# A change to a kernel

A Trainium2 kernel in raw Bass. Each change is traced through the code before it is run; then its result is given, and at the end why.

## The inputs

From the reference program:

~~~python
D_MODEL = 1024
BATCH = 1
SEQ = 256
DEPTH = 2
N_MIXERS = 2
EPS = 1e-6
GLA_HEADS = 4
GLA_DK = D_MODEL // 2 // GLA_HEADS
GLA_DV = D_MODEL // GLA_HEADS
GLA_GATE_RANK = 16
GLA_GATE_NORM = 16.0
GLA_CHUNK = 64
GLA_IN = 2 * GLA_HEADS * GLA_DK + 2 * GLA_HEADS * GLA_DV + GLA_GATE_RANK
MOBA_HEADS = 8
MOBA_HD = D_MODEL // MOBA_HEADS
MOBA_BLOCK = 256
MOBA_TOPK = 3
MOBA_QCHUNK = 64
MOBA_IN = 3 * MOBA_HEADS * MOBA_HD
ROPE_THETA = 10000.0
D_FF = 4 * D_MODEL
N_GLA_LAYERS = (DEPTH + 1) // 2
N_MOBA_LAYERS = DEPTH // 2
kernel_name = "hybrid_gla_moba_adaln_trunk"
_drawn_inputs = setup_inputs
def setup_inputs(seed: int = 0) -> dict:
    key = jax.random.key(seed)
    ks = jax.random.split(key, 20)
    D = D_MODEL
    nrm = lambda k, shape, fan_in: jax.random.normal(k, shape, jnp.float32) * (fan_in ** -0.5)
    x = jax.random.normal(ks[0], (BATCH, SEQ, D), jnp.float32)
    c = jax.random.normal(ks[1], (BATCH, D), jnp.float32)
    positions = jnp.broadcast_to(jnp.arange(SEQ, dtype=jnp.int32), (BATCH, SEQ))
    return {
        "x": x,
        "c": c,
        "positions": positions,
        "ada_w": nrm(ks[2], (DEPTH, D, 6 * D), D),
        "ada_b": 0.01 * jax.random.normal(ks[3], (DEPTH, 6 * D), jnp.float32),
        "norm_mix_g": 1.0 + 0.05 * jax.random.normal(ks[4], (DEPTH, D), jnp.float32),
        "norm_mlp_g": 1.0 + 0.05 * jax.random.normal(ks[5], (DEPTH, D), jnp.float32),
        "gla_w_in": nrm(ks[6], (N_GLA_LAYERS, D, GLA_IN), D),
        "gla_w_gate_up": nrm(ks[7], (N_GLA_LAYERS, GLA_GATE_RANK, GLA_HEADS * GLA_DK), GLA_GATE_RANK),
        "gla_b_gate": 0.01 * jax.random.normal(ks[8], (N_GLA_LAYERS, GLA_HEADS * GLA_DK), jnp.float32),
        "gla_onorm_g": 1.0 + 0.05 * jax.random.normal(ks[9], (N_GLA_LAYERS, GLA_DV), jnp.float32),
        "gla_w_out": nrm(ks[10], (N_GLA_LAYERS, GLA_HEADS * GLA_DV, D), GLA_HEADS * GLA_DV),
        "moba_w_in": nrm(ks[11], (N_MOBA_LAYERS, D, MOBA_IN), D),
        "moba_q_norm_g": 1.0 + 0.05 * jax.random.normal(ks[12], (N_MOBA_LAYERS, MOBA_HD), jnp.float32),
        "moba_k_norm_g": 1.0 + 0.05 * jax.random.normal(ks[13], (N_MOBA_LAYERS, MOBA_HD), jnp.float32),
        "moba_w_out": nrm(ks[14], (N_MOBA_LAYERS, MOBA_HEADS * MOBA_HD, D), MOBA_HEADS * MOBA_HD),
        "mlp_w1": nrm(ks[15], (DEPTH, D, D_FF), D),
        "mlp_w2": nrm(ks[16], (DEPTH, D_FF, D), D_FF),
    }
def setup_inputs(seed=0):
    import zlib
    import numpy as np
    out = dict(_drawn_inputs(seed))
    spreads = {}
    factors = {'gla_b_gate': 8.0, 'moba_q_norm_g': 8.0, 'moba_k_norm_g': 8.0}
    for name, (base, spread) in spreads.items():
        noise = np.random.default_rng([zlib.crc32(name.encode()), seed]).standard_normal(out[name].shape)
        drawn = base * np.exp(spread * noise) if base else spread * noise
        out[name] = __import__('jax').numpy.asarray(drawn.astype(out[name].dtype))
    for name, factor in factors.items():
        out[name] = (out[name] * factor).astype(out[name].dtype)
    return out
~~~

## The kernel

This version passes the check below. Parts that the changes do not touch are left out, as marked.

~~~python
from contextlib import ExitStack
import concourse.bass as bass
from concourse import mybir
F32 = mybir.dt.float32
F32R = mybir.dt.float32r
I32 = mybir.dt.int32
ALU = mybir.AluOpType
ACT = mybir.ActivationFunctionType
X_AXIS = mybir.AxisListType.X
P = 128
TB = 2
COLS = 512
# ... lines 13 to 21 left out
def trunk_kernel(nc, x_d, c_d, pos_d, ada_w, ada_b, mix_g, mlp_g, gla_in, gla_up, gla_bg, gla_og,
# ... lines 23 to 47 left out
    with ctx:
# ... lines 49 to 137 left out
        ps = ctx.enter_context(nc.psum_tensor("ps", [P, 8, COLS], F32))
# ... lines 139 to 158 left out
        ada_pe = sem("ada_pe")
# ... lines 160 to 170 left out
        xT_ok, hA_ok, hD_ok = sem("xT_ok"), sem("hA_ok"), sem("hD_ok")
        ahi_ok, a_ok = sem("ahi_ok"), sem("a_ok")
        in_out = sem("in_out")
        relu_ok, tr_ok, sq_ok, mhi_ok, m_ok = (sem("relu_ok"), sem("tr_ok"), sem("sq_ok"),
                                               sem("mhi_ok"), sem("m_ok"))
        y_ok = sem("y_ok")
        dve_step, act_step = sem("dve_step"), sem("act_step")
        oT_ok = sem("oT_ok")
        z_p, kT_p, qT_p, kt_p, att_p, u_p, o_p, glr_p = (sem("z_p"), sem("kT_p"), sem("qT_p"), sem("kt_p"),
                                                         sem("att_p"), sem("u_p"), sem("o_p"), sem("glr_p"))
        glr_ok, z_ok, ez_ok, G_ok, eG_ok, kd_ok, qd_ok = (sem("glr_ok"), sem("z_ok"), sem("ez_ok"), sem("G_ok"),
                                                          sem("eG_ok"), sem("kd_ok"), sem("qd_ok"))
        kt_ok, zero_ok, att_ok, st_ok, oss_ok, or0_ok = (sem("kt_ok"), sem("zero_ok"), sem("att_ok"), sem("st_ok"),
                                                         sem("oss_ok"), sem("or0_ok"))
        on_ok, ot_ok, za_ok = sem("on_ok"), sem("ot_ok"), sem("za_ok")
        tok_used, tab_ok = sem("tok_used"), sem("tab_ok")
        bss_ok, br0_ok, rot_ok, rT_p, rT_ok = (sem("bss_ok"), sem("br0_ok"), sem("rot_ok"), sem("rT_p"),
                                               sem("rT_ok"))
        s_p, mx_ok, ex_ok, pn_ok, pT_p, pT_ok = (sem("s_p"), sem("mx_ok"), sem("ex_ok"), sem("pn_ok"),
                                                 sem("pT_p"), sem("pT_ok"))
        C_MIX, C_MLP = 0, DEPTH * KC
        C_BG = C_MLP + DEPTH * KC
        C_AB = C_BG + GH
        N_ROWS = C_AB + DEPTH * 4 * KC
        N_VEC = 3 + 2 * DEPTH
        ADA_FIRST = ADA_PE
        SETS_SILU_SIN, SETS_LN_EXP = "silu_and_others", "natural_log_exp_and_others"
        def ada_turn(b):
            return b // 2 - 2
        SCORES_AT = [(4, 1), (4, 2), (4, 3), (5, 0), (5, 1), (5, 2), (5, 3), (6, 0)]
        PROBS_AT = [(4, 3), (5, 0), (5, 1), (5, 2), (5, 3), (6, 0), (6, 1), (6, 2)]
        VALUES_AT = [(5, 1), (5, 1), (5, 2), (5, 3), (6, 1), (6, 1), (6, 2), (6, 3)]
        N_PAIRS = [0, 4, 12, 20]
        N_PAIRS_ADA = 10
        A_NORM, A_OUT = [0, 8, 16, 28], [4, 24]
        def tile(tb):
            return slice(tb * P, (tb + 1) * P)
        def acc_slot(b):
            return (b + 4) % ADA_ACC
        def acc_of(b):
            return late_acc[:, b - 18] if 18 <= b < 22 else ada_acc[:, acc_slot(b)]
        def pair_of(b):
            two = late_acc[:, b - 18:b - 16] if 18 <= b < 22 else ada_acc[:, acc_slot(b):acc_slot(b) + 2]
            return two.rearrange("p a n -> p (a n)")
        def in_bank(n, tb):
            return 4 + 2 * (n % 2) + tb
        def y_bank(mlp, half, tb):
            return 4 + 2 * tb + half if mlp else 2 * half + tb
        def turn_after(at):
            return (at[0] + (at[1] + 1) // 4, (at[1] + 1) % 4)
        def prob_bank(h):
            return 1 if h < 5 else 5
        def norm_bank(v):
            return 4 if v % 2 else 0
        def ss_done(i, half):
            return i + 1 if i < TB else TB + 2 * (i - TB) + half + 1
        def x_done(v, tb, half):
            return 4 * (v - 1) + (2 * half + tb if v == 1 else 2 * tb + half) + 1
        def chunk_at(v, k):
            return norm_bank(v) + 2 * (k // 4) + k % 2, ((k % 4) // 2) * SEQ
        block = ctx.enter_context(nc.Block())
        def ada_pair(s):
            return ada_raw[:, s % 2].rearrange("p (k a) n -> p k (a n)", k=2)
        def ada_part(b, half):
            l, n = b // 12, b % 12
            src = ada_w[l, half * 4 * P:(half + 1) * 4 * P, n * COLS:(n + 1) * COLS]
            return src.rearrange("(k p) n -> p k n", p=P)
        @block.gpsimd
        def _(pool):
            def vec(at, n, src):
                nc.gpsimd.dma_start(rows[at:at + n, :], src).then_inc(vec_in, 16)
            nc.gpsimd.dma_start(pos_i[:, :], pos_d[0, :].rearrange("(b p) -> b p", p=P)).then_inc(pos_in, 16)
            vec(C_MIX, DEPTH * KC, mix_g.rearrange("l (k p) -> (l k) p", p=P))
            vec(C_MLP, DEPTH * KC, mlp_g.rearrange("l (k p) -> (l k) p", p=P))
            vec(C_BG, GH, gla_bg[0, :].rearrange("(k p) -> k p", p=P))
            for l in range(DEPTH):
                for s in range(2):
                    vec(C_AB + (2 * l + s) * 2 * KC, 2 * KC,
                        ada_b[l, 3 * s * D:(3 * s + 2) * D].rearrange("(k p) -> k p", p=P))
            nc.gpsimd.memset(glr_w[:, :, :], 0.0).then_inc(pool_set, 1)
# ... lines 251 to 257 stand in the diff
                                    ).then_inc(glr_in, 16)
            for k in range(4):
                nc.gpsimd.dma_start(glr_up[32 * k:32 * k + RANK, :], gla_up[0]).then_inc(glr_in, 16)
            def load(s):
                b, q = 4 + 2 * (s // 4), s % 4
                l, n = b // 12, b % 12
                src = ada_w[l, q * 2 * P:(q + 1) * 2 * P, n * COLS:(n + 2) * COLS]
                nc.gpsimd.dma_start(ada_pair(s), src.rearrange("(k p) n -> p k n", p=P)
                                    ).then_inc(ada_sw_in[s % 2], 16)
            for s in range(2):
                pool.wait_ge(ada_pe, 6 + s + 1)
                load(s)
            nc.gpsimd.dma_start(keep[:, :], keep_d).then_inc(con_in, 16)
            nc.gpsimd.dma_start(onorm[:, :], gla_og.to_broadcast([P, DV])).then_inc(con_in, 16)
            for s in range(2, 4 * N_PAIRS_ADA):
                pool.wait_ge(ada_mac, 2 * (s - 1))
                load(s)
                if s == 5:
                    nc.gpsimd.dma_start(amask[:, :], amask_d).then_inc(mask_in, 16)
                    for i in range(2):
                        nc.gpsimd.dma_start(gates[:, i], ada_b[0:1, (3 * i + 2) * D:(3 * i + 3) * D].to_broadcast([P, D])
                                            ).then_inc(gb_in[0], 16)
        @block.sync
        def _(sp):
            def load_ada(b, half):
                if b == 3:
                    sp.wait_ge(ada_pe, half + 1)
                sp.dma_start(ada_raw[:, half], ada_part(b, half)).then_inc(ada_in[half], 16)
            def load_pre(i, b):
                for half in range(2):
                    sp.dma_start(ada_pre[2 * i + half], ada_part(b, half)).then_inc(ada_pre_in[2 * i + half], 16)
            def load_piece(m, slot, src):
                if not (isinstance(m, int) and m < RAW):
                    sp.wait_ge(lo_made, 2 * (m - RAW) + 2)
                dst = w_raw[:, slot]
                if src.shape[1] == COLS:
                    dst = dst.rearrange("p u (k n) -> p (u k) n", k=2)
                sp.dma_start(dst, src.rearrange("(k p) n -> p k n", p=P)).then_inc(raw_in[slot], 16)
            sp.dma_start(c_rows[:, :], c_d[0, :].rearrange("(k p) -> k p", p=P)).then_inc(c_in, 16)
            sp.dma_start(eye[:, :], eye_d).then_inc(c_in, 16)
            for tb in range(TB):
                sp.dma_start(x[:, tb], x_d[0, tb * P:(tb + 1) * P, :]).then_inc(x_in[tb], 16)
            for half in range(2):
                load_ada(0, half)
            load_pre(0, 2)
            def gate_biases(l):
                for s in range(2):
                    sp.dma_start(gates[:, s], ada_b[l:l + 1, (3 * s + 2) * D:(3 * s + 3) * D].to_broadcast([P, D])
                                 ).then_inc(gb_in[l], 16)
            def rotary_in():
                sp.wait_ge(x_new, x_done(1, 1, 1))
                sp.dma_start(gains[:, 0], moba_qg.to_broadcast([P, HD])).then_inc(tab_in, 16)
                sp.dma_start(gains[:, 1], moba_kg.to_broadcast([P, HD])).then_inc(tab_in, 16)
            def mixer(l):
                w_in, w_out = mix_w[l]
                order = [(n, d) for n in range(MIX_BLOCKS) for d in range(2)]
                if l == 0:
                    order[1:3] = [(1, 0), (0, 1)]
                for i, (n, d) in enumerate(order):
                    w, c0 = (w_in, MIX_IN[l][n] * COLS) if n < 6 else (w_out, (n - 6) * COLS)
                    m = mix_base[l] // 2 + i
                    if l == 1 and n >= 6:
                        k = 2 * (n - 6) + d
                        load_piece(m, m % RAW, w[2 * k * P:2 * (k + 1) * P, :])
                    else:
                        load_piece(m, m % RAW, w[4 * d * P:4 * (d + 1) * P, c0:c0 + COLS])
                    if l == 0 and i == 1:
                        load_pre(1, 1)
                        for half in range(2):
                            load_ada(3, half)
                    if l == 1 and (n, d) == (1, 1):
                        sp.wait_ge(x_new, x_done(2, 1, 1))
                        gate_biases(1)
            def mlp(l):
                base = mlp_base[l] // 2
                def w1(j, d, m, slot):
                    load_piece(m, slot, w1_d[l, 4 * d * P:4 * (d + 1) * P, bass.ds(j * COLS, COLS)])
                def w2(j, d, m, slot):
                    load_piece(m, slot, w2_d[l, bass.ds(j * COLS + 2 * d * P, 2 * P), :])
                for j in range(2):
# ... lines 338 to 359 left out
        def _(pe):
# ... lines 361 to 365 left out
            def project(u0, banks, a_wait=None, side={}):
                for u in range(4):
                    pe.wait_ge(lo_made, u0 + u + 1)
                    if a_wait is not None:
                        pe.wait_ge(a_ok, a_wait + u + 1)
# ... lines 371 to 378 left out
            def project_tiles(u0, banks, a_wait=None, side={}, y_done=False):
                for tb in range(TB):
                    for u in range(4):
                        if tb == 0:
                            pe.wait_ge(lo_made, u0 + u + 1)
                        if a_wait is not None:
                            pe.wait_ge(a_ok, a_wait + 4 * tb + u + 1)
# ... lines 386 to 406 left out
            def ada_rows(b, half, bank):
# ... lines 408 to 419 left out
                z.then_inc(ada_pe, 1)
# ... lines 421 to 429 left out
            def turn_norm(v, tb):
                pe.wait_ge(xn_ok, 2 * v + tb + 1)
                if v > 0 and tb == 1:
                    pe.wait_ge(a_ok, A_NORM[v] + 4)
# ... lines 434 to 464 left out
            def out_project(side, side2):
                def turn():
                    pe.wait_ge(a_ok, A_OUT[0] + 4)
# ... lines 468 to 539 left out
                for u in range(4 if l + 1 < DEPTH else 0):
                    for h in range(2):
                        z = last(1, h, u)
                    z.then_inc(unit_used, 1)
                    if u == 2:
                        pe.wait_ge(gate_ok, 4 * l + 4)
                        pe.wait_ge(mod_red, 4 + v + 2)
                        turn_norm(v + 1, 0)
                for h in range(2 if l + 1 == DEPTH else 0):
                    for u in range(4):
                        z = three(ps[:, y_bank(1, h, 1), :], m_hi[:, u, tile(1)], m_lo[:, u, tile(1)],
                                  u, slice(h * COLS, (h + 1) * COLS), False, u == 3)
                        if h == 1:
                            z.then_inc(unit_used, 1)
                    if h == 0:
                        z.then_inc(y_ok, 1)
            def gla():
                def glr():
                    pe.wait_ge(glr_in, 80)
                    for k in range(KC):
                        j = k % 4
                        z = mm(ps[32 * j:32 * j + 32, 0, 0:SEQ], glr_w[:, k, :], hT[:, k, :], start=k < 4, stop=k >= 4)
                    z.then_inc(glr_p, 1)
                def logits():
                    pe.wait_ge(glr_ok, 1)
                    for h in range(GH):
                        z = mm(ps[:, h // 2, (h % 2) * SEQ:(h % 2 + 1) * SEQ], glr_up[:, h * DK:(h + 1) * DK],
                               glrT[:, :], start=True, stop=True)
                    z.then_inc(z_p, 1)
                def turn_tok(which, bank, done):
                    for h in range(GH):
                        for tb in range(TB):
                            z = tr(ps[:, bank + h // 2, (h % 2) * SEQ + tb * P:(h % 2) * SEQ + (tb + 1) * P],
                                   g_tok[:, which, tb, h * DK:(h + 1) * DK], eye[:, :])
                    z.then_inc(done, 1)
                def turn_k():
                    pe.wait_ge(in_out, 2)
                    turn_tok(0, 2, kT_p)
                def turn_q():
                    pe.wait_ge(in_out, 4)
                    pe.wait_ge(z_ok, GH)
                    pe.wait_ge(za_ok, GH)
                    turn_tok(1, 0, qT_p)
                def turn_tail():
                    pe.wait_ge(kd_ok, 1)
                    for tb in range(TB):
                        for h in range(GH):
                            z = tr(ps[:, 2 + tb, h * DK:(h + 1) * DK], k_tailT[:, h, tile(tb)], eye[:, :])
                    z.then_inc(kt_p, 1)
                def scores():
                    pe.wait_ge(qd_ok, 1)
                    for tb in range(TB):
                        for h in range(GH):
                            z = mm(ps[:, tb, h * P:(h + 1) * P], k_inv[:, h, tile(tb)], q_dec[:, h, tile(tb)],
                                   start=True, stop=True)
                    z.then_inc(att_p, 1)
                def update(h):
                    if h == 0:
                        pe.wait_ge(att_ok, 1)
                        pe.wait_ge(kt_ok, 1)
                        pe.wait_ge(in_out, 6)
                    elif h >= 2:
                        pe.wait_ge(in_out, 8)
                        pe.wait_ge(st_ok, h - 1)
                    for c in range(NCH - 1):
                        q = slice(64 * (c % 2), 64 * (c % 2) + 64)
                        z = mm(ps[:, 2 * (h % 2) + c % 2, (c // 2) * DV:(c // 2 + 1) * DV],
                               k_tail[q, c // 2, h, :], g_v[q, c // 2, h * DV:(h + 1) * DV], start=True, stop=True)
                    z.then_inc(u_p, 1)
                def output(pair):
                    pe.wait_ge(st_ok, 3 + pair)
                    for tb in range(TB):
                        for h in (2 * pair, 2 * pair + 1):
                            o = ps[:, 2 * pair + tb, (h % 2) * DV:(h % 2 + 1) * DV]
                            z = mm(o, att[:, tb, h, :], g_v[:, tb, h * DV:(h + 1) * DV], start=True, stop=True)
                            for c in (2 * tb, 2 * tb + 1):
                                if c == 0:
                                    continue
                                q = slice(64 * (c % 2), 64 * (c % 2) + 64)
                                z = mm(o[q], q_dec[:, h, c * L:(c + 1) * L], state[c][:, h, :],
# ... lines 620 to 625 stand in the diff
                    ada_cols(i, i - 2)
                def first_blocks(sides):
                    for s, (n, u) in enumerate(FIRST):
                        pe.wait_ge(lo_made, mix_base[0] + s + 1)
                        if n == 0:
                            pe.wait_ge(a_ok, u + 1)
                        if (n, u) == (0, 2):
                            pe.wait_ge(mod_red, 4)
                        for k in range(2):
                            for tb in range(TB):
                                z = three(ps[:, in_bank(n, tb), :], a_hi[:, 2 * u + k, tile(tb)],
                                          a_lo[:, 2 * u + k, tile(tb)], s % SPLIT, slice(k * COLS, (k + 1) * COLS),
                                          u == 0 and k == 0, u == 3 and k == 1)
                            if (s, k) in sides:
                                sides[s, k]()
                        z.then_inc(unit_used, 1)
                        if (s, 2) in sides:
                            sides[s, 2]()
                sides = [None, None,
                         {0: turn_k, 1: turn_q, 3: turn_tail},
                         {0: scores, 2: lambda: update(0), 3: lambda: update(1)},
# ... lines 647 to 654 stand in the diff
                turn_o(0)
                pe.wait_ge(on_ok, 2)
                for i in range(2):
                    fin_gate(4 + i, 2 + i)
            def moba():
                def gate1():
                    pe.wait_ge(a_ok, A_NORM[2] + 8)
                    for i in range(2):
                        fin_gate(16 + i, 2 + i)
                def turn_rot(n):
                    pe.wait_ge(rot_ok, n + 1)
                    if n == 0:
                        pe.wait_ge(gate_ok, 6)
                    if n > 0:
                        pe.wait_ge(rT_ok, n)
                    for h in range(4):
                        for tb in range(TB):
                            z = tr(ps[:, 2 + h // 2, (h % 2) * SEQ + tb * P:(h % 2) * SEQ + (tb + 1) * P],
                                   b_r[:, tb, h * HD:(h + 1) * HD], eye[:, :])
                    z.then_inc(rT_p, 1)
                def scores(h):
                    if h == 6:
                        pe.wait_ge(a_ok, A_OUT[1] + 1)
                    elif h > 0:
                        pe.wait_ge(mx_ok, 2 * h)
                    pe.wait_ge(rT_ok, 2 if h < 4 else 4)
                    bank = 0 if h < 6 else 4
                    mm(ps[:, bank, 0:P], b_qT[:, h, 0:P], b_kT[:, h, 0:P], start=True, stop=True)
                    mm(ps[:, bank, P:3 * P], b_qT[:, h, P:2 * P], b_kT[:, h, :], start=True, stop=True
                       ).then_inc(s_p, 1)
                def turn_p(h):
                    if h == 5:
                        pe.wait_ge(a_ok, A_OUT[1] + 2)
                    elif h > 0:
                        pe.wait_ge(pT_ok, h)
                    pe.wait_ge(pn_ok, h + 1)
                    for i in range(3):
                        z = tr(ps[:, prob_bank(h), i * P:(i + 1) * P], b_p[:, h % 4, i * P:(i + 1) * P], eye[:, :])
                    z.then_inc(pT_p, 1)
                def values(h):
                    pe.wait_ge(in_out, 22 if h < 4 else 24)
                    pe.wait_ge(pT_ok, h + 1)
                    o = ps[:, 4 + h // 2, (h % 2) * SEQ:(h % 2 + 1) * SEQ]
                    mm(o, b_v[:, 0, h * HD:(h + 1) * HD], b_pT[:, h % 4, 0:SEQ], start=True, stop=True)
                    z = mm(o[:, P:2 * P], b_v[:, 1, h * HD:(h + 1) * HD], b_pT[:, h % 4, SEQ:3 * P],
                           start=False, stop=True, skip_group_check=True)
                    if h % 2 == 1:
                        z.then_inc(oT_ok, 1)
                def after(n, u):
                    if (n, u) == (1, 0):
                        gate1()
                    if u == 0 and 2 <= n < 6:
                        turn_rot(n - 2)
                    for h in range(MH):
                        if PROBS_AT[h] == (n, u):
                            turn_p(h)
                    for h in range(MH):
                        if VALUES_AT[h] == (n, u):
                            values(h)
                    for h in range(MH):
                        if SCORES_AT[h] == (n, u):
                            scores(h)
                for n in range(6):
                    if n >= 2:
                        pe.wait_ge(in_out, 12 + 2 * (n - 1))
                    else:
                        pe.wait_ge(x_new, x_done(2, n, 1))
                    u0, banks = mix_base[1] + 4 * n, (in_bank(n, 0), in_bank(n, 1))
                    if n == 0:
                        project_tiles(u0, banks, A_NORM[2], {(0, 3): lambda: turn_norm(2, 1)})
                    else:
                        project(u0, banks, None, {u: (lambda u=u: after(n, u)) for u in range(4)})
                u0 = mix_base[1] + 6 * 4
                def head(k, tb, half):
                    return three(ps[:, y_bank(0, half, tb), :], a_hi[:, k, tile(tb)], a_lo[:, k, tile(tb)],
                                 k % SPLIT, slice(half * COLS, (half + 1) * COLS), k == 0, k == MH - 1)
                for k in range(4):
                    pe.wait_ge(lo_made, u0 + k + 1)
                    pe.wait_ge(a_ok, A_OUT[1] + k // 2 + 1)
                    for tb in range(TB):
# ... lines 735 to 744 left out
                for half in range(2):
                    for k in (4, 5):
                        if half == 0:
                            pe.wait_ge(lo_made, u0 + k + 1)
                            pe.wait_ge(a_ok, A_OUT[1] + 3)
                        head(k, 0, half)
                for half in range(2):
                    for k in (6, 7):
                        if half == 0:
                            pe.wait_ge(lo_made, u0 + k + 1)
                            pe.wait_ge(a_ok, A_OUT[1] + 4)
# ... lines 756 to 775 left out
        def _(act):
# ... lines 777 to 827 left out
            def ada_out(i):
                act.wait_ge(ada_pe, 2 * i + 2)
# ... lines 830 to 882 left out
            def gla():
                def glr():
# ... lines 885 to 925 left out
                def k_in():
                    glr()
# ... lines 928 to 1076 left out
        def _(dve):
# ... lines 1078 to 1211 left out
            def a_low(i, q, src, ts):
                dve.wait_ge(ahi_ok, i + 1)
                V.tensor_tensor(a_lo[:, 2 * q:2 * q + 2, ts], src, a_hi[:, 2 * q:2 * q + 2, ts].bitcast(F32),
                                ALU.subtract).then_inc(a_ok, 1)
# ... lines 1216 to 1233 left out
            def gla():
                def logits():
# ... lines 1236 to 1309 left out
                tasks = {
                    (2, 1): [logits], (2, 2): [cumulate], (2, 3): [keys], (3, 1): [queries, zero],
# ... lines 1312 to 1527 left out
    after = i[:, None] <= i[None, :]
# ... lines 1529 to 1550 left out
~~~

## The check

Each version is built for the chip and then run in the instruction-level simulator with its race detector on. The run must end, and the outputs must be finite and agree with the reference within bounds. A version can fail by a data race, a semaphore race, a deadlock, NaN or inf, wrong values, a read of memory that it has not written, or a refusal by the build. The simulator fills memory that was never written with NaN and refuses most reads of bytes that still belong to an earlier tile.

## Change 1, to the kernel above

~~~diff
--- before.py
+++ after.py
@@ -251,7 +251,7 @@
             nc.gpsimd.memset(glr_up[:, :], 0.0).then_inc(pool_set, 1)
             pool.wait_ge(pool_set, 2)
             nc.gpsimd.dma_start(inv_f[:, :], invf_d.to_broadcast([P, HD // 2])).then_inc(ang_in, 16)
-            pool.wait_ge(ada_pe, 4)
+            pool.wait_ge(ada_pe, 6)
             with nc.allow_non_contiguous_dma(reason="sixteen columns"):
                 nc.gpsimd.dma_start(glr_w[:, :, 0:RANK],
                                     gla_in[0, :, gla_in.shape[2] - RANK:].rearrange("(k p) n -> p k n", p=P)
@@ -620,6 +620,7 @@
                                        start=False, stop=True, skip_group_check=True)
                     z.then_inc(o_p, 1)
                 def second_rows(i):
+                    pe.wait_ge(a_ok, 2)
                     for half in range(2):
                         ada_rows(ADA_FIRST[i], half, i - 2)
                 def second_cols(i):
@@ -647,8 +648,8 @@
                          {0: lambda: update(2), 1: lambda: update(3), 2: lambda: output(0), 3: lambda: output(1)},
                          {}]
                 pe.wait_ge(mod_red, 2)
-                first_blocks({(1, 2): lambda: second_rows(2), (2, 2): lambda: second_rows(3),
-                              (3, 0): lambda: (second_cols(2), second_cols(3)), (5, 2): glr, (6, 2): logits})
+                first_blocks({(0, 2): lambda: second_rows(2), (1, 2): lambda: (second_cols(2), second_rows(3)),
+                              (2, 0): lambda: second_cols(3), (5, 2): glr, (6, 2): logits})
                 for n in range(2, 6):
                     pe.wait_ge(in_out, 2 * (n - 1))
                     project(mix_base[0] + 4 * n, (in_bank(n, 0), in_bank(n, 1)), None, sides[n])
~~~

### Trace

1. The hunks in diff order.
 - Pool: the wait before the `glr_w` DMA goes from `ada_pe` 4 to 6.
 - `second_rows`: gains `pe.wait_ge(a_ok, 2)` ahead of `ada_rows(ADA_FIRST[i], half, i - 2)`, PSUM banks 0 and 1.
 - `first_blocks` sides: rows(2) moves from (1,2) to (0,2). Rows(3) moves from (2,2) to (1,2), now behind cols(2). Cols(3) moves from (3,0) to (2,0). `glr` at (5,2) and `logits` at (6,2) stay.

2. Numbering of `ada_pe`. Each `ada_rows` ends in `z.then_inc(ada_pe, 1)`. Two blocks precede, giving 4. Rows(2) gives 5 and 6, rows(3) gives 7 and 8. This agrees with `act.wait_ge(ada_pe, 2 * i + 2)`: 6 for i=2 and 8 for i=3. The increment order is unchanged, since rows(2) still precedes rows(3) on the in-order PE queue.

3. Can the Pool wait for 6 close a cycle? Rows(2) is issued after s=0. `glr` with `pe.wait_ge(glr_in, 80)` comes at (5,2), much later. Nothing printed between needs `glr_in`. Pool's next waits are 7 and 8 anyway (`6 + s + 1`), and `keep`, `onorm` follow those already. `inv_f` is issued before the wait. `glr_w` is memset earlier, with `pool.wait_ge(pool_set, 2)`, so a later DMA only delays the fill. No cycle comes from it.

4. Are the operands of rows(2) and rows(3) loaded in time? SP issues `load_pre(1, 1)` and both `load_ada(3, half)` after piece i=1. Block 3 waits only for `ada_pe` 1 and 2, reached before the first blocks. Pieces 0 and 1 have `m < RAW` if RAW is at least 2, hence no `lo_made` wait. PE's waits on those DMA semaphores sit inside `ada_rows`, whose body is left out; they travel with the call. Pool overwrites `ada_raw` with `load(0)` and `load(1)` after `ada_pe` 7 and 8, which remain the two rows(3) increments, so that reuse stays ordered.

5. Banks 0 and 1. Norm 0 has `norm_bank(0)` = 0, and `chunk_at(0,k)` puts k=0,2 in bank 0, k=1,3 in bank 1, k=4..7 in banks 2 and 3. Does rows(2) in bank 0 now overtake a reader? At (0,2) PE has waited only for `a_ok` 1, so k=2 could still be pending in bank 0. The added `a_ok` 2 covers q=1: `a_low` waits `ahi_ok` and increments after its subtraction, and those halves derive from k=0..3. Formerly s=1's `pe.wait_ge(a_ok, u + 1)` with u=1 gave the same value. The replacement wait restores it.

6. Does waiting for `a_ok` 2 after s=0 stall anyone? `A_OUT[0]` = 4 shows that norm 0 makes four increments. The old PE also needed `a_ok` 2 before giving `unit_used` 2, and here `unit_used` 1 is already given when the wait begins. The q=0,1 halves need `mod_red` 2, awaited before `first_blocks`. That closes without new dependence on PE.

7. Cols(2) before rows(3). Cols(2) depends on ACT's `ada_out(2)`, which needs `ada_pe` 6, met by rows(2). Rows(3) goes to bank 1, cols(2) to bank 0, so different banks are touched. Cols(3) then rewrites bank 1 after `ada_out(3)` drains it, as in the old order. Does any copy in ACT wait for more than it now gets? Cols(2) used to be reached with three `unit_used` increments given; now it has two, and cols(3) also has two rather than three. A weight split placed on ACT ahead of `ada_out(3)` and waiting for `unit_used` 3 would hang. The ACT order and SPLIT are left out, so this stays open but unsupported.

8. The `mod_red` 4 wait is at (0,2) of FIRST. The piece order (0,0),(1,0),(0,1),(1,1) suggests FIRST index 4. Cols(3) is issued at s=2, ahead of it, so that wait still follows its producers.

9. Is cols(3) safe inside the accumulation of s=2? Unit s=2 would be block 1, accumulating in `in_bank(1, tb)` = 6 and 7. A `first_mm` clears only its own bank and quadrants, as the Trainium skill's PSUM page states. Bank 1 is not 6 or 7, so partial sums survive. `glr` in bank 0 and `logits` in banks 0 and 1 come after `mod_red` 4 has shown both column results consumed.

10. Weighing: the riskiest new access is rows(2) writing bank 0 and rows(3) bank 1 so early, closed by `pe.wait_ge(a_ok, 2)`. The remaining risk is a hang through an unseen ACT or DVE wait on `unit_used` 3. The printed lines show no cycle or race; the forecast is a pass.

Verdict before the run: it passes the check (chance of passing: 80 in 100).

### Result

The version passed the check. It also gave the right result on a Trainium2 chip.

## Why change 1 passed

A near version failed with a data race:

~~~text
PsumBankConflict: PSUM bank conflict (core 0): PE WRITE(ps) and the earlier Activation READ(ps) both use PSUM bank 0, partitions 0-31, and nothing orders them: the earlier instruction is Activation instruction #14 and engine PE is only synchronized with Activation instructions through #12.
Prior Instruction I-2706 : ACT Activation wait:S[xT_ok]>=1 out=[dt.float32@arena_set+2560:[[14848, 128], [1, 256]]] in=[dt.float32@ps_set+256:[[4096, 128], [1, 256]], dt.float32@modc_set+2:[[64, 128], [1, 1]], dt.float32@modc_set+10:[[64, 128], [1, 1]], 0] func=ActivationFunctionType.Identity  update:S[hA_ok]++1
[cut]
~~~

From that version to this one:

~~~diff
--- before.py
+++ after.py
@@ -621,4 +621,5 @@
                     z.then_inc(o_p, 1)
                 def second_rows(i):
+                    pe.wait_ge(a_ok, 2)
                     for half in range(2):
                         ada_rows(ADA_FIRST[i], half, i - 2)
~~~

The riskiest place is `second_rows(2)`, moved to side `(0, 2)`, where it writes bank `i - 2` = 0. `first_blocks` has by then waited only for `a_ok` 1 (s=0, u=0). `chunk_at(0, k)` puts k=2 at bank 0, columns 256 on, and k=3 in bank 1. So chunks of the first norm may still be being read.

The near version shows this. The Activation instruction in its message reads `ps_set+256` with `modc_set+2` and `modc_set+10`, which is the k=2 chunk in bank 0, and increments `hA_ok`. PE was ordered only through Activation #12, and the reader is #14. The message does not name the PE write; likely it is `second_rows(2)`.

The only differing line, `pe.wait_ge(a_ok, 2)`, removes the report. `a_low` waits `ahi_ok`, subtracts and then increments `a_ok`, so the second increment stands behind the chunks of q=1; the calls that fix that order are left out. Before the change `(1, 2)` followed s=1, whose `pe.wait_ge(a_ok, u + 1)` gave 2 if FIRST[1] is (0, 1), as the load order suggests.

The deciding rule, from the Trainium skill's PSUM page and the message: two engines on one bank and quadrant need an order, even at disjoint columns. The near version on a chip: not run.

The trace in hindsight. Step 5 decided it: at `(0, 2)` only `a_ok` 1 has been awaited, k=2,3 lie in banks 0 and 1, and the added wait for 2 covers them. The near version's message confirms the k=2 read. The doubt in step 7, an unseen wait for `unit_used` 3 (recounted: three increments at the old `(3, 0)`, two at the new `(1, 2)` and `(2, 0)`), is settled by the pass in the simulator and on the chip: no hang. Steps 4, 7, 8 and 9 rested on left-out lines (`ada_rows`, `ada_out`, the FIRST list, the producers of `mod_red`), and step 5 on the unprinted calls of `a_low`.

To carry over. When a matmul side task moves earlier on the PE queue, list the waits it used to stand behind, and check that each earlier reader of its PSUM bank, at any columns, is still ordered before it.
